# A change to a kernel

A Trainium2 kernel in raw Bass. Each change is traced through the code before it is run; then its result is given, and at the end why.

## The inputs

From the reference program:

~~~python
D_MODEL = 1024
BATCH = 1
SEQ = 512
DEPTH = 2
D_MIX = D_MODEL
HEAD_DIM = 64
H_FOX = 6
FOX_W = H_FOX * HEAD_DIM
CONV_GROUPS = 4
CONV_W = CONV_GROUPS * HEAD_DIM
CONV_K = 3
H_MLA = 6
Q_LORA = 256
KV_LORA = 256
QK_NOPE = 64
QK_ROPE = 32
V_DIM = 64
MLA_W = H_MLA * V_DIM
N_OUT_HEADS = D_MIX // HEAD_DIM
IN_W = 3 * FOX_W + H_FOX + 3 * CONV_W + Q_LORA + KV_LORA + QK_ROPE
ROPE_THETA = 10000.0
Q_BLOCK = 128
D_FF = 2816
N_EXPERTS = 8
TOP_K = 2
D_EXPERT = 3584
MOE_BLOCK = 128
N_DENSE = (DEPTH + 1) // 2
N_MOE = DEPTH // 2
ALPHA = (2 * DEPTH) ** 0.25
BETA = (8 * DEPTH) ** -0.25
LN_EPS = 1e-5
RMS_EPS = 1e-6
kernel_name = 'hybrid_fox_conv_mla_deepnorm_moe'
_drawn_inputs = setup_inputs
def setup_inputs(seed: int = 0) -> dict:
    key = jax.random.key(seed)
    ks = jax.random.split(key, 24)
    def nrm(k, shape, scale):
        return jax.random.normal(k, shape, jnp.float32) * scale
    return {
        'x': nrm(ks[0], (BATCH, SEQ, D_MODEL), 1.0),
        'c': nrm(ks[1], (BATCH, D_MODEL), 1.0),
        'w_mod': nrm(ks[2], (DEPTH, D_MODEL, 6 * D_MODEL), 0.3 * D_MODEL ** -0.5),
        'b_mod': nrm(ks[3], (DEPTH, 6 * D_MODEL), 0.02),
        'w_in': nrm(ks[4], (DEPTH, D_MODEL, IN_W), D_MODEL ** -0.5),
        'b_fgate': jnp.linspace(1.0, 5.0, H_FOX, dtype=jnp.float32)[None, :] + nrm(ks[5], (DEPTH, H_FOX), 0.1),
        'w_conv': nrm(ks[6], (DEPTH, CONV_K, CONV_W), CONV_K ** -0.5),
        'q_norm_g': 1.0 + nrm(ks[7], (DEPTH, Q_LORA), 0.02),
        'kv_norm_g': 1.0 + nrm(ks[8], (DEPTH, KV_LORA), 0.02),
        'w_uq': nrm(ks[9], (DEPTH, Q_LORA, H_MLA * (QK_NOPE + QK_ROPE)), Q_LORA ** -0.5),
        'w_ukv': nrm(ks[10], (DEPTH, KV_LORA, H_MLA * (QK_NOPE + V_DIM)), KV_LORA ** -0.5),
        'head_norm_g': 1.0 + nrm(ks[11], (DEPTH, D_MIX), 0.02),
        'w_o': nrm(ks[12], (DEPTH, D_MIX, D_MODEL), BETA * D_MIX ** -0.5),
        'ln1_g': 1.0 + nrm(ks[13], (DEPTH, D_MODEL), 0.02),
        'ln1_b': nrm(ks[14], (DEPTH, D_MODEL), 0.02),
        'ln2_g': 1.0 + nrm(ks[15], (DEPTH, D_MODEL), 0.02),
        'ln2_b': nrm(ks[16], (DEPTH, D_MODEL), 0.02),
        'ffn_w_gate': nrm(ks[17], (N_DENSE, D_MODEL, D_FF), D_MODEL ** -0.5),
        'ffn_w_up': nrm(ks[18], (N_DENSE, D_MODEL, D_FF), D_MODEL ** -0.5),
        'ffn_w_down': nrm(ks[19], (N_DENSE, D_FF, D_MODEL), BETA * D_FF ** -0.5),
        'router_w': nrm(ks[20], (N_MOE, D_MODEL, N_EXPERTS), D_MODEL ** -0.5),
        'exp_w_gate': nrm(ks[21], (N_MOE, N_EXPERTS, D_MODEL, D_EXPERT), D_MODEL ** -0.5),
        'exp_w_up': nrm(ks[22], (N_MOE, N_EXPERTS, D_MODEL, D_EXPERT), D_MODEL ** -0.5),
        'exp_w_down': nrm(ks[23], (N_MOE, N_EXPERTS, D_EXPERT, D_MODEL), BETA * D_EXPERT ** -0.5),
    }
def setup_inputs(seed=0):
    import zlib
    import numpy as np
    out = dict(_drawn_inputs(seed))
    spreads = {}
    factors = {'q_norm_g': 8.0, 'kv_norm_g': 5.372, 'head_norm_g': 4.138}
    for name, (base, spread) in spreads.items():
        noise = np.random.default_rng([zlib.crc32(name.encode()), seed]).standard_normal(out[name].shape)
        drawn = base * np.exp(spread * noise) if base else spread * noise
        out[name] = jnp.asarray(drawn.astype(out[name].dtype))
    for name, factor in factors.items():
        out[name] = (out[name] * factor).astype(out[name].dtype)
    return out
~~~

## The kernel

This version passes the check below. Parts that the changes do not touch are left out, as marked.

~~~python
import concourse.bass as bass
from concourse import mybir
from contextlib import ExitStack
P = 128
T, D = 512, 1024
TC, DC = T // P, D // P
NL = 2
HEADS, HD = 6, 64
KQ_MLA = 96
ROPE = 32
IN_W = 2470
FF, FE, NE = 2816, 3584, 8
# ... lines 13 to 18 left out
C_ID, C_ONE, C_TRI, C_STRI, C_MASK, C_COS, C_SIN, C_IOTA, C_REV, C_ROW, C_EPS = (
    0, 128, 256, 384, 512, 640, 704, 768, 1280, 1288, 1296)
C_W = 1300
RING = 6
# ... lines 23 to 30 left out
def program(nc, a, out, ybuf):
    fp32, f32r, i32, u32 = mybir.dt.float32, mybir.dt.float32r, mybir.dt.int32, mybir.dt.uint32
    ACT, ALU, AX = mybir.ActivationFunctionType, mybir.AluOpType, mybir.AxisListType
    ds = bass.ds
    MUL, ADD, SUB, MAX, MIN = ALU.mult, ALU.add, ALU.subtract, ALU.max, ALU.min
    ctx = ExitStack()
    with ctx:
        start = (nc.sbuf_base + 31) // 32 * 32
        used = [start]
        def at(name, shape, dt, offset=None):
            size = 4
            for n in shape[1:]:
                size *= n
            if offset is None:
                offset = used[0]
                used[0] += (size + 31) // 32 * 32
            return nc.alloc_sbuf_tensor_at(name, shape, dt, offset=offset)
        sems = {}
        def sem(name):
            if name not in sems:
                sems[name] = ctx.enter_context(nc.semaphore(name))
            return sems[name]
        X = at("X", [P, TC, D], fp32)
        XL = at("XL", [P, TC, D], f32r, start)
        HTH = at("HTH", [P, DC, T], f32r)
        hth_at = start + 16384
        HTL = at("HTL", [P, DC, T], f32r)
        htl_at = hth_at + 16384
        RAW = [at(f"RAW{i}", [P, UNIT], fp32) for i in range(RING)]
        WH = [at(f"WH{i}", [P, UNIT], f32r) for i in range(RING)]
# ... lines 61 to 67 stand in the diff
        CACT = at("CACT", [P, DC], fp32)
# ... lines 69 to 78 stand in the diff
        BNS = at("BNS", [P, 2, 12], fp32)
        MV = at("MV", [P, 2, 2], fp32)
        LNS = at("LNS", [P, 2, 2], fp32)
        RW = at("RW", [P, DC, NE], fp32)
        RWH = at("RWH", [P, DC, NE], f32r)
# ... lines 84 to 89 stand in the diff
        arena = used[0]
        QA = at("QA", [P, HEADS, TC, KQ_MLA], fp32)
        KA = at("KA", [P, HEADS, TC, KQ_MLA], fp32)
        VA = at("VA", [P, HEADS, TC, HD], fp32)
        zr_at = used[0]
        ZR = at("ZR", [P, TC, ZW], fp32)
        oa_at = used[0]
        OA = at("OA", [P, TC, 16, HD], fp32)
        assert used[0] <= nc.sbuf_usable_end, (used[0], nc.sbuf_usable_end)
        MACC = [at(f"MACC{i}", [P, D], fp32, oa_at + 4096 * i) for i in range(2)]
        MODW = [at(f"MODW{i}", [P, D], fp32, oa_at + 4096 * (2 + i)) for i in range(2)]
# ... lines 101 to 103 left out
        QT = [at(f"QT{i}", [P, T], fp32, hth_at + 8192 + 2048 * i) for i in range(2)]
        KT = [at(f"KT{i}", [P, T], fp32, hth_at + 12288 + 2048 * i) for i in range(2)]
        SQ = [at(f"SQ{i}", [P, TC, KQ_MLA], fp32, zr_at + 3072 * i) for i in range(2)]
        SK = [at(f"SK{i}", [P, TC, KQ_MLA], fp32, zr_at + 3072 * i + 1536) for i in range(2)]
        PR = [at(f"PR{i}", [P, T], fp32, zr_at + 6144 + 2048 * i) for i in range(2)]
        PTS = [at(f"PTS{i}", [P, T], fp32, zr_at + 10240 + 2048 * i) for i in range(2)]
        RTMP = at("RTMP", [P, 4, HEADS * TC * 16], fp32, zr_at + 14336)
        WCV = at("WCV", [P, 3, 256], fp32, oa_at + 8192)
        OSQ = at("OSQ", [P, TC, D], fp32, arena)
        ACC = at("ACC", [P, DC, T], fp32, arena)
        HAH = at("HAH", [P, 2, T], f32r, arena + 16384)
        HAL = at("HAL", [P, 2, T], f32r, arena + 20480)
# ... lines 116 to 122 stand in the diff
        assert arena + 45056 + 16384 <= nc.sbuf_usable_end
        PS = ctx.enter_context(nc.psum_tensor("PS", [P, 8, 512], fp32))
        w_in = a["w_in"].rearrange("l (k p) n -> l p k n", p=P)
        w_mod = a["w_mod"].rearrange("l (k p) n -> l p k n", p=P)
# ... lines 127 to 137 left out
        def load(eng, c, d6, src, k, n):
            if c >= RING:
                eng.wait_ge(split, c - RING + 1 + RING * d6)
            dst = RAW[c % RING][:, 0:k * n].rearrange("p (k n) -> p k n", k=k)
            eng.dma_start(dst, src).then_inc(raw_ready[c % RING], 16)
        def round_unit(eng, c, d6, n=UNIT):
# ... lines 144 to 148 left out
        def rest_unit(eng, c, d6, n=UNIT):
            s = c % RING
            eng.wait_ge(rounded, c + 1 + RING * d6)
            eng.tensor_tensor(WL[s][:, 0:n], RAW[s][:, 0:n], WH[s][:, 0:n].bitcast(fp32), SUB).then_inc(split, 1)
# ... lines 153 to 159 left out
        te_t, te_a, te_h, te_l = sem("te_transposed"), sem("te_scaled"), sem("te_rounded"), sem("te_split")
        TE = {}
        for l in range(NL):
            for j, (stage, _) in enumerate([("h1", 8), ("c", 4), ("o", 8), ("h2", 8)]):
                TE[stage, l] = 28 * l + [0, 8, 12, 20][j]
        TE_X = 28 * NL
        def te_scale(eng, m, md, bank, n, scale, bias=0.0):
            eng.wait_ge(te_t, m + 1 + md)
            if m >= 2:
                eng.wait_ge(te_l, m - 1 + md)
            eng.activation(TMP[:, m % 2, 0:n], PS[:, bank, 0:n], ACT.Identity, bias=bias, scale=scale).then_inc(te_a, 1)
        def te_split(eng, m, md, k, n):
            eng.wait_ge(te_a, m + 1 + md)
            eng.tensor_copy(HTH[:, k, 0:n], TMP[:, m % 2, 0:n]).then_inc(te_h, 1)
            eng.wait_ge(te_h, m + 1 + md)
            eng.tensor_tensor(HTL[:, k, 0:n], TMP[:, m % 2, 0:n], HTH[:, k, 0:n].bitcast(fp32), SUB).then_inc(te_l, 1)
        def te_transposes(eng, m, bank, srcs):
# ... lines 177 to 182 stand in the diff
        MOD_WHEN = {(0, 0): [2], (0, 1): [3], (0, 2): [4], (0, 3): [5], (0, 4): [6, 7],
                    (1, 0): [8], (1, 1): [9], (1, 2): [10], (1, 3): [11], (1, 4): []}
        def mod_bank(c, j):
            return ((c + 1) % 2) * 4 + (2 if c < 4 else j * 2)
        def mod_load(eng, q):
# ... lines 188 to 192 left out
            eng.dma_start(MACC[q % 2][0:1, :], a["b_mod"][l:l + 1, s * D:(s + 1) * D]).then_inc(macc_init, 16)
            for k in range(DC):
# ... lines 195 to 197 left out
                eng.dma_start(MODW[m % 2][:, :], w_mod[l, :, k, s * D:(s + 1) * D]).then_inc(modw_ready[m % 2], 16)
        def mod_sum(eng, q):
            eng.wait_ge(macc_init, 16 * (q + 1))
            for k in range(DC):
# ... lines 202 to 205 left out
                eng.scalar_tensor_tensor(out=MACC[q % 2][:, :], in0=MODW[m % 2][:, :], scalar=CACT[:, k:k + 1],
                                         in1=MACC[q % 2][:, :], op0=MUL, op1=ADD).then_inc(modw_used, 1)
# ... lines 208 to 227 left out
        def shift_col(l, j, k):
            return MODC[:, 4 * l + 2 * j, k:k + 1]
        def scale_col(l, j, k):
            return MODC[:, 4 * l + 2 * j + 1, k:k + 1]
# ... lines 232 to 240 left out
        osq, on_sum, on_sqrt, on_rd, on_done = (sem("on_" + s) for s in ("sq", "sum", "sqrt", "rd", "done"))
        ln_v, ln_s, ln_n, ln_x, lnr_load = (sem("ln_" + s) for s in ("var", "sqrt", "norm", "x", "rows"))
# ... lines 243 to 247 left out
        def stage_head(eng, hb, h, p, K, wait):
# ... lines 249 to 251 left out
            eng.tensor_copy(SK[p][:, :, 0:K], KA[:, ds(h, 1), :, 0:K]).then_inc(A["staged"], 1)
        def att_tq(eng, hb, p, K, first=False):
# ... lines 254 to 264 left out
        def att_score(eng, hb, i, p, K, first=False):
# ... lines 266 to 271 left out
        def att_tp(eng, hb, i, wait=True):
# ... lines 273 to 287 left out
        def att_pe(eng, l, g):
# ... lines 289 to 309 left out
            if g == 0:
                eng.wait_ge(gate_q, 2 * (l + 1))
                eng.wait_ge(te_l, TE["c", l] + 4)
# ... lines 313 to 323 left out
        def att_act(eng, l, g):
            K, b = (HD + 2, KQ_MLA)[g], ATT(l, g)
            def qev(hb, p):
                eng.wait_ge(A["tq"], hb + 1)
                eng.copy(QT[p][0:K, :], PS[0:K, 6, :]).then_inc(A["qev"], 1)
# ... lines 329 to 335 left out
            def pev(hb, i, wait=True):
# ... lines 337 to 340 left out
                eng.copy(PTS[i % 2][:, 0:n], PS[:, 4 + i % 2, 0:n]).then_inc(A["pev"], 1)
# ... lines 342 to 361 left out
        def att_dve(eng, l, g):
# ... lines 363 to 366 left out
            def soft(hb, i, p):
                eng.wait_ge(A["score"], 4 * hb + i + 1)
                diag = PS[:, i, i * P:(i + 1) * P]
                eng.tensor_tensor(diag, diag, CST[:, C_MASK:C_MASK + P], ADD).then_inc(A["mask"], 1)
# ... lines 371 to 409 left out
        def ln_dve(eng, n, src, ready, dst_last=None):
            def tail(i):
# ... lines 412 to 417 left out
                eng.tensor_tensor(X[:, i, :], X[:, i, :], LNR[:, 1, :], ADD).then_inc(ln_x, 1)
            for i in range(TC):
# ... lines 420 to 427 left out
                eng.scalar_tensor_tensor(out=X[:, i, :], in0=X[:, i, :], scalar=ALPHA, in1=t[:, :],
                                         op0=MUL, op1=ADD).then_inc(ln_bn, 1)
# ... lines 430 to 445 left out
        def ln_act(eng, n):
            for i in range(TC):
                m = 4 * n + i
                eng.wait_ge(ln_bn, 5 * m + 5)
                eng.activation(LNS[:, i % 2, 0:1], MV[:, i % 2, 1:2], ACT.Sqrt, bias=CST[:, C_EPS:C_EPS + 1]).then_inc(ln_s, 1)
                eng.wait_ge(ln_v, m + 1)
                eng.activation(X[:, i, :], X[:, i, :], ACT.Identity, bias=LNS[:, i % 2, 1:2],
                               scale=LNS[:, i % 2, 0:1]).then_inc(ln_n, 1)
        def ln_rows(eng, n):
# ... lines 455 to 459 left out
            else:
                eng.wait_ge(y_st, CLEARED + 16 * NE)
            for j, name in enumerate((f"ln{w + 1}_g", f"ln{w + 1}_b")):
                eng.dma_start(LNR[:, j, :], a[name][l:l + 1, :].to_broadcast([P, D])).then_inc(lnr_load, 16)
        silu_done, hm_done, hh_done, hl_done = (sem(s) for s in ("silu", "h_product", "h_rounded", "h_split"))
# ... lines 465 to 471 stand in the diff
            def unit(s, g, j):
                return s.base + 4 + j, s.G * s.e + g - 1
            def unit0(s, j):
                return s.base + j, s.G * s.e
            def last(s, j):
                return s.base + 4 + j, s.G * s.e + s.G - 1
# ... lines 478 to 484 stand in the diff
                for w in range(2):
                    for half in range(2):
                        c, d = units(2 * w + half)
                        if half == 0 and not first:
                            eng.wait_ge(hm_done if w else silu_done, sw.gb + g)
                        eng.wait_ge(split, used_at((c, d)))
                        s = c % RING
                        for fc in range(2):
                            for kk in range(4):
                                k, o = 4 * half + kk, kk * 256 + fc * P
                                for j, (wt, xt) in enumerate(((WH, xh), (WL, xh), (WH, xl))):
                                    ins = eng.matmul(PS[:, 2 * w + fc, 0:N], wt[s][:, o:o + P], xt[:, k, 0:N],
                                                     start=(k == 0 and j == 0), stop=(k == DC - 1 and j == 2))
                        ins.then_inc(unit_used, 1)
            def down(g, units):
                (c0, d0), (c1, d1) = units(4), units(5)
                eng.wait_ge(hl_done, sw.gb + g + 1)
                eng.wait_ge(split, used_at((c1, d1)))
                for dc in range(DC):
                    if small:
                        o = PS[:, 4 + dc // 2, dc % 2 * 256:dc % 2 * 256 + N]
                    else:
                        eng.wait_ge(dtaken, DC * (sw.gb + g) + DC + dc - 3)
# ... lines 508 to 520 left out
                else:
                    ins.then_inc(dpart, 1)
                    eng.wait_ge(dpart, DC * (sw.gb + g + 1))
                    eng.sem_inc(unit_used, 1)
            if small:
                for b in range(4):
                    ins = eng.matmul(PS[:, 4 + b, :], ZERO[:, 0:P], ZERO[:, :], start=True, stop=False,
                                     skip_group_check=True)
                ins.then_inc(dpart, DC * sw.G)
            gate_up(0, sw.unit0, True)
# ... lines 531 to 538 stand in the diff
            def body(g, first):
                for j in range(2):
                    round_unit(eng, *sw.unit(g, j))
                silu0(g - 1, first)
                for j in range(2, 4):
                    round_unit(eng, *sw.unit(g, j))
                if not first:
                    eng.wait_ge(unit_used, used_at(sw.unit(g - 1, 5)))
                rounded_h(g - 1)
                for j in range(4, 6):
                    round_unit(eng, *sw.unit(g, j))
            def silu0(g, first):
                if first:
                    eng.wait_ge(unit_used, used_at(sw.unit0(1)))
                else:
                    eng.wait_ge(hl_done, sw.gb + g)
                    eng.wait_ge(unit_used, used_at(sw.unit(g, 1)))
                eng.activation(SIL[:, :, 0:N], PS[:, 0:2, 0:N], ACT.Silu).then_inc(silu_done, 1)
            for j in range(4):
                round_unit(eng, *sw.unit0(j))
            body(1, True)
            with eng.Fori(2, sw.G) as g:
                body(g, False)
            silu0(sw.G - 1, False)
            eng.wait_ge(unit_used, used_at(sw.unit(sw.G - 1, 5)))
# ... lines 564 to 570 stand in the diff
                up = PS[:, 2:4, 0:N]
                eng.tensor_tensor(SIL[:, :, 0:N], SIL[:, :, 0:N], up, MUL).then_inc(hm_done, 1)
            def low_h(g):
                eng.wait_ge(hh_done, sw.gb + g + 1)
                eng.tensor_tensor(HAL[:, :, 0:N], SIL[:, :, 0:N], HAH[:, :, 0:N].bitcast(fp32), SUB).then_inc(hl_done, 1)
            def take_down(g, units):
                for dc in range(DC):
                    eng.wait_ge(dpart, DC * (sw.gb + g) + dc + 1)
                    eng.tensor_tensor(ACC[:, dc, 0:N], ACC[:, dc, 0:N], PS[:, 4 + dc % 4, 0:N], ADD).then_inc(dtaken, 1)
# ... lines 580 to 589 left out
            if not small:
                eng.memset(ACC[:, :, 0:N], 0.0).then_inc(dve_acc, 1)
                eng.wait_ge(dve_acc, sw.x + 1)
            for j in range(4):
                rest_unit(eng, *sw.unit0(j))
            body(1, True)
            with eng.Fori(2, sw.G) as g:
# ... lines 597 to 607 stand in the diff
                    ins = eng.tensor_copy(ACC[:, 2 * b:2 * b + 2, 0:N],
                                          PS[:, 4 + b, :].rearrange("p (a n) -> p a n", a=2)[:, :, 0:N])
                ins.then_inc(dtaken, DC * sw.G)
            else:
                take_down(sw.G - 1, None)
            if small:
                eng.sem_inc(dve_acc, 1)
            eng.wait_ge(dtaken, DC * (sw.gb + sw.G + 1))
            eng.sem_inc(acc_done, 1)
        dve_acc, ht_done = sem("acc_cleared"), sem("h_transposed")
        def narrow_pe(eng, sw):
            def gate_up(g, units, w, first):
                for half in range(2):
                    c, d = units(2 * w + half)
                    if half == 0 and not first:
                        eng.wait_ge(hm_done if w else silu_done, sw.gb + g)
# ... lines 624 to 631 left out
            def turn(g):
                eng.wait_ge(hm_done, sw.gb + g + 1)
# ... lines 634 to 636 left out
            def down(g, units):
                eng.wait_ge(hl_done, sw.gb + g + 1)
# ... lines 639 to 646 left out
            for b in range(2):
                ins = eng.matmul(PS[:, 4 + b, :], ZERO[:, 0:P], ZERO[:, :], start=True, stop=False,
                                 skip_group_check=True)
            ins.then_inc(dpart, DC * sw.G)
            for w in range(2):
                gate_up(0, sw.unit0, w, True)
            with eng.Fori(1, sw.G) as g:
                gate_up(g, lambda j: sw.unit(g, j), 0, False)
# ... lines 655 to 661 stand in the diff
            def silu(g, gate):
                eng.wait_ge(unit_used, gate)
                eng.activation(SIL[:, 0, 0:256], PS[:, 0, 0:256], ACT.Silu).then_inc(silu_done, 1)
            def rounded_h(g):
                eng.wait_ge(ht_done, sw.e * sw.G + g + 1)
                eng.activation(HAH[:, :, 0:P], PS[:, 1, 0:256].rearrange("p (f n) -> p f n", n=P), ACT.Copy).then_inc(hh_done, 1)
            def body(g, first):
                for j in range(2):
                    round_unit(eng, *sw.unit(g, j))
                if not first:
                    eng.wait_ge(hl_done, sw.gb + g - 1)
                silu(g - 1, used_at(sw.unit0(1) if first else sw.unit(g - 1, 1)))
                for j in range(2, 4):
                    round_unit(eng, *sw.unit(g, j))
                if not first:
                    eng.wait_ge(unit_used, used_at(sw.unit(g - 1, 5)))
                rounded_h(g - 1)
                for j in range(4, 6):
                    round_unit(eng, *sw.unit(g, j))
            for j in range(4):
                round_unit(eng, *sw.unit0(j))
            body(1, True)
            with eng.Fori(2, sw.G) as g:
# ... lines 685 to 694 stand in the diff
                eng.wait_ge(unit_used, up)
                eng.tensor_tensor(SIL[:, 0, 0:256], SIL[:, 0, 0:256], PS[:, 2, 0:256], MUL).then_inc(hm_done, 1)
            def low_h(g):
                eng.wait_ge(hh_done, sw.gb + g + 1)
                eng.tensor_tensor(HAL[:, :, 0:P], PS[:, 1, 0:256].rearrange("p (f n) -> p f n", n=P),
                                  HAH[:, :, 0:P].bitcast(fp32), SUB).then_inc(hl_done, 1)
            def body(g, first):
                for j in range(2):
                    rest_unit(eng, *sw.unit(g, j))
                product(g - 1, used_at(sw.unit0(3) if first else sw.unit(g - 1, 3)))
                for j in range(2, 4):
                    rest_unit(eng, *sw.unit(g, j))
                low_h(g - 1)
                for j in range(4, 6):
                    rest_unit(eng, *sw.unit(g, j))
            for j in range(4):
                rest_unit(eng, *sw.unit0(j))
# ... lines 712 to 721 stand in the diff
        def swi_load(eng, kind, sw):
            up, dn = up_w[kind], dn_w[kind]
            e = sw.e
            def gu(units, g):
                for w in range(2):
                    for half in range(2):
                        load(eng, *units(2 * w + half), up[w][:, ds(e * DC + 4 * half, 4), ds(g * 256, 256)], 4, 256)
            def dn_(units, g):
                for fc in range(2):
                    load(eng, *units(4 + fc), dn[:, ds(e * 2 * sw.G + 2 * g + fc, 1), :], 1, D)
            gu(sw.unit0, 0)
            with eng.Fori(1, sw.G) as g:
                gu(lambda j: sw.unit(g, j), g)
                dn_(lambda j: sw.unit(g, j), g - 1)
            dn_(lambda j: sw.last(j - 4), sw.G - 1)
        def by_width(eng, count, body, widths=WIDTHS):
# ... lines 738 to 752 left out
        def _(sp):
            sp.dma_start(CST[:, :], a["consts"]).then_inc(loads, 16)
            sp.dma_start(VROW[0:8, :], a["c"].rearrange("b (k p) -> (b k) p", p=P)).then_inc(loads, 16)
            sp.dma_start(VROW[8:12, :], a["q_norm_g"].rearrange("l (k p) -> (l k) p", p=P)).then_inc(loads, 16)
            sp.dma_start(VROW[12:16, :], a["kv_norm_g"].rearrange("l (k p) -> (l k) p", p=P)).then_inc(loads, 16)
            sp.dma_start(VROW[16:32, :], a["head_norm_g"].rearrange("l (k p) -> (l k) p", p=P)).then_inc(loads, 16)
            sp.dma_start(X[:, :, :], x_d).then_inc(loads, 16)
            for l in range(NL):
                sp.dma_start(BF[:, l, :], a["b_fgate"][l:l + 1, :].to_broadcast([P, HEADS])).then_inc(loads, 16)
            sp.dma_start(RW[:, :, :], a["router_w"][0].rearrange("(k p) e -> p k e", p=P)).then_inc(loads, 16)
            sp.wait_ge(modw_used, 12)
            for l in range(NL):
                b = BASE[l]
                for c in range(5):
                    n = win_cols(c)
                    for u in range(4):
                        load(sp, b + 4 * c + u, 0, w_in[l, :, 2 * u:2 * u + 2, 512 * c:512 * c + n], 2, n)
                for j, (w, o) in enumerate(((w_uq, 0), (w_uq, 480), (w_ukv, 0), (w_ukv, 512))):
# ... lines 771 to 776 stand in the diff
                else:
                    with sp.Fori(0, NE) as e:
                        swi_load(sp, 1, Swi(SWI_BASE[1], EXP_G, FFN_G, 1, e))
            for i in range(TC):
                sp.wait_ge(ln_x, 12 + i + 1)
                sp.dma_start(out_d[:, i, :], X[:, i, :]).then_inc(sem("out_stored"), 16)
            sp.wait_ge(sem("out_stored"), 16 * TC)
        @block.gpsimd
        def _(pool):
            step = [0]
            def link(ins):
                step[0] += 1
                ins.then_inc(pool_step, 1)
                pool.wait_ge(pool_step, step[0])
            mod_load(pool, 0)
            mod_load(pool, 1)
            for l in range(NL):
# ... lines 794 to 797 left out
                for c in range(5):
                    for q in MOD_WHEN[l, c]:
                        if l == 1:
                            pool.wait_ge(te_t, TE["o", 0] + 8)
# ... lines 802 to 834 left out
            for i in range(TC):
                if i >= 2:
                    pool.wait_ge(ln_bn, 5 * (12 + i - 2) + 1)
                else:
                    pool.wait_ge(y_t, 4 * NE)
# ... lines 840 to 844 left out
        def _(act):
            act.wait_ge(vrow_t, 1)
            act.activation(CACT[:, :], PS[:, 0, 0:DC], ACT.Silu).then_inc(y_out, 4)
            act.copy(VCOL[:, :], PS[:, 0, DC:32]).then_inc(vcol, 1)
            for l in range(NL):
# ... lines 850 to 857 left out
                def z_take(c):
                    for i in range(TC):
                        bank = c % 2 * 4 + i
                        act.wait_ge(unit_used, b + 4 * c + 4)
                        src = PS[:, bank, :]
# ... lines 863 to 887 left out
                act.activation(FG[:, 2, :], FG[:, 2, :], ACT.Ln, bias=1.0).then_inc(gate_l, 1)
# ... lines 889 to 894 left out
                act.activation(SS[:, 0, 0:8], SS[:, 0, 0:8], ACT.Sqrt, bias=CST[:, C_EPS + 1:C_EPS + 2],
                               scale=1.0 / 256).then_inc(rstd_s, 1)
# ... lines 897 to 902 left out
                for j in range(4):
                    for i in range(TC):
                        act.wait_ge(unit_used, b + 20 + j + 1)
                        src = PS[:, j % 2 * 4 + i, :]
# ... lines 907 to 926 left out
                act.activation(SS[:, 1, :], SS[:, 1, :], ACT.Sqrt, bias=CST[:, C_EPS + 1:C_EPS + 2],
                               scale=1.0 / HD).then_inc(on_sqrt, 1)
                for k in range(DC):
                    g = VCOL[:, 8 + 8 * l + O_ORDER[k]:8 + 8 * l + O_ORDER[k] + 1]
                    te_scale(act, TE["o", l] + k, 0, k, T, g)
                for n in range(30, 32):
                    round_unit(act, b + n, 0)
                ln_act(act, 2 * l)
# ... lines 935 to 956 stand in the diff
                    else:
                        act.wait_ge(y_t, 4 * e + sb + 1)
                    if sb == 0:
                        act.wait_ge(y_st, CLEARED + 16 * e)
                    ins = act.copy(YT[:, sb, 0:512], PS[:, 4 + sb % 2 * 2, :])
                    ins.then_inc(y_out, 1 if sb < blocks - 1 else 5 - blocks)
                act.wait_ge(sem("y_out_dve"), 4 * e + 8)
                act.wait_ge(y_out, 4 * e + 8)
                yv = ybuf.rearrange("(b p) d -> p b d", p=P)
                act.dma_start(yv[:, ds(4 * e, blocks), :], YT[:, 0:blocks, :]).then_inc(y_st, 16)
            expert(act, body)
            ln_act(act, 3)
            act.wait_ge(y_st, CLEARED + 16 * NE)
        @block.vector
        def _(dv):
            def link(ins):
                steps["dve"] += 1
                ins.then_inc(dve, 1)
                dv.wait_ge(dve, steps["dve"])
            dv.memset(ZERO[:, :].bitcast(fp32), 0.0).then_inc(zero_done, 1)
            dv.sem_inc(dtaken, DC)
# ... lines 978 to 982 left out
            for l in range(NL):
# ... lines 984 to 1004 left out
                dv.scalar_tensor_tensor(out=FG[:, 3, :], in0=FG[:, 0, :], scalar=0.0, in1=FG[:, 2, :],
                                        op0=MIN, op1=SUB).then_inc(gate_f, 1)
# ... lines 1007 to 1015 left out
                dv.tensor_tensor(KRO[:, :, 16:32], kt[2], kt[3], ADD).then_inc(kr_done, 1)
# ... lines 1017 to 1039 left out
                dv.tensor_tensor(q1, rt[0], rt[1], SUB).then_inc(rope_done, 1)
                dv.tensor_tensor(q2, rt[2], rt[3], ADD).then_inc(rope_done, 1)
                dv.wait_ge(A["staged"], ATT(l, 1))
                dv.tensor_copy(KA[:, :, :, 64:96], KRO[:, :, :].unsqueeze(1).to_broadcast([P, HEADS, TC, ROPE])).then_inc(rope_done, 1)
# ... lines 1044 to 1046 left out
                for i in range(TC):
                    dv.wait_ge(osq, 4 * l + i + 1)
                    dv.tensor_reduce(SS[:, 1, 16 * i:16 * i + 16], OSQ[:, i, :].rearrange("p (h d) -> p h d", d=HD),
                                     AX.X, ADD).then_inc(on_sum, 1)
# ... lines 1051 to 1053 left out
                for i in range(TC):
                    dv.tensor_tensor(OA[:, i, :, :], OA[:, i, :, :],
                                     SS[:, 1, 16 * i:16 * i + 16].unsqueeze(2).to_broadcast([P, 16, HD]), MUL).then_inc(on_done, 1)
# ... lines 1057 to 1066 left out
            dv.tensor_tensor(RWL[:, :, :], RW[:, :, :], RWH[:, :, :].bitcast(fp32), SUB).then_inc(sem("router_split"), 1)
            v8 = [RT8[:, j, :].rearrange("p (i e) -> p i e", e=NE) for j in range(10)]
# ... lines 1069 to 1075 left out
            for c in range(2):
                link(dv.tensor_reduce(v1[c], v8[0], AX.X, MAX))
                link(dv.tensor_tensor(v8[1], v8[0], b1(c), ALU.is_equal))
                link(dv.tensor_tensor(v8[1], v8[1], rev, MUL))
                link(dv.tensor_reduce(v1[2], v8[1], AX.X, MAX))
                link(dv.tensor_tensor(v8[3 + c], b1(2), rev, ALU.is_equal))
                if c == 0:
                    link(dv.scalar_tensor_tensor(out=RT8[:, 0, :], in0=RT8[:, 3, :], scalar=-3.0 * BIG, in1=RT8[:, 0, :],
                                                 op0=MUL, op1=ADD))
            dv.tensor_tensor(v1[4], v1[1], v1[0], SUB).then_inc(sem("route_diff"), 1)
            dv.tensor_tensor(RT8[:, 5, :], RT8[:, 3, :], RT8[:, 4, :], ADD).then_inc(sem("chosen"), 1)
            dv.wait_ge(sem("route_exp"), 1)
            link(dv.tensor_scalar(v1[6], v1[5], 1.0, None, ADD))
            link(dv.reciprocal(v1[6], v1[6]))
            link(dv.tensor_tensor(v1[7], v1[5], v1[6], MUL))
            dv.wait_ge(sem("places"), 1)
# ... lines 1092 to 1098 stand in the diff
                link(dv.tensor_reduce(v1[2], v8[8], AX.X, ADD))
                link(dv.tensor_copy(ROWI[:, c, :], v1[2]))
# ... lines 1101 to 1115 stand in the diff
                    else:
                        dv.wait_ge(y_t, 4 * e + sb + 1)
                    if sb == 0:
                        dv.wait_ge(y_st, CLEARED + 16 * e)
                    ins = dv.tensor_copy(YT[:, sb, 512:1024], PS[:, 5 + sb % 2 * 2, :])
                    ins.then_inc(sem("y_out_dve"), 1 if sb < blocks - 1 else 5 - blocks)
# ... lines 1122 to 1124 left out
            link(dv.tensor_tensor(X[:, :, :], XH[:, :, :].bitcast(fp32), XL[:, :, :].bitcast(fp32), ADD))
            def ready(i):
                dv.wait_ge(sem(f"y_back{i % 2}"), 32 * (i // 2 + 1))
                y0, y1 = YG[i % 2]
                link(dv.tensor_scalar(y0[:, :], y0[:, :], RT1[:, 6, i:i + 1], None, MUL))
                link(dv.scalar_tensor_tensor(out=y0[:, :], in0=y1[:, :], scalar=RT1[:, 7, i:i + 1], in1=y0[:, :],
# ... lines 1131 to 1133 left out
        def _(pe):
            pe.wait_ge(loads, 16 * 9)
            pe.transpose(PS[:, 0, 0:32], VROW[:, :], CST[0:32, C_ID:C_ID + 32]).then_inc(vrow_t, 1)
# ... lines 1137 to 1139 left out
            for l in range(NL):
# ... lines 1141 to 1151 left out
                pe.wait_ge(te_l, TE["h1", l] + 8)
# ... lines 1153 to 1208 left out
                pe.wait_ge(te_l, TE["o", l] + 8)
# ... lines 1210 to 1224 left out
                pe.wait_ge(te_l, TE["h2", l] + 8)
                if l == 0:
                    swi_pe(pe, Swi(SWI_BASE[0], FFN_G, 0, 0), T)
            pe.wait_ge(sem("router_split"), 1)
            for i in range(TC):
                for k in range(DC):
                    for j, (ht, wt) in enumerate(((HTH, RWH), (HTH, RWL), (HTL, RWH))):
                        ins = pe.matmul(PS[:, 0, i * NE:(i + 1) * NE], ht[:, k, i * P:(i + 1) * P], wt[:, k, :],
# ... lines 1233 to 1235 left out
            for i in range(TC + 1):
                for j in range(min(i + 1, TC)):
                    w = CST[:, C_STRI:C_STRI + P] if j == i else ones
                    ins = pe.matmul(PS[:, 1, i * NE:(i + 1) * NE], w, RT8[:, 5, j * NE:(j + 1) * NE],
                                    start=(j == 0), stop=(j == min(i, TC - 1)))
# ... lines 1241 to 1267 stand in the diff
                        pe.wait_ge(sem("y_out_dve"), 4 * e + sb + 3)
                    for k in range(DC):
                        ins = pe.transpose(PS[:, 4 + sb % 2 * 2 + k // 4, k % 4 * P:(k % 4 + 1) * P],
                                           ACC[:, k, sb * P:(sb + 1) * P], ident)
                    ins.then_inc(y_t, 1 if sb < blocks - 1 else 5 - blocks)
# ... lines 1273 to 1295 left out
def kernel(**inputs):
# ... lines 1297 to 1307 left out
    ybuf = nc.dram_tensor("expert_rows", (NE * T, D), mb.dt.float32, kind="Internal").ap()
    program(nc, aps, out, ybuf)
    return run(nc, [arrays], core_ids=[0]).results[0]["out"]
~~~

## The check

Each version is built for the chip and then run in the instruction-level simulator with its race detector on. The run must end, and the outputs must be finite and agree with the reference within bounds. A version can fail by a data race, a semaphore race, a deadlock, NaN or inf, wrong values, a read of memory that it has not written, or a refusal by the build. The simulator fills memory that was never written with NaN and refuses most reads of bytes that still belong to an earlier tile. The race detector takes semaphore waits and drains, with what follows from them, as order. Queue order serves between TensorE's matmuls and transposes, except in the row-tile case below; on another engine it does not order a compute instruction's write after an earlier compute instruction's read, whatever the distance. It also counts as data races, when nothing orders them, two engines on one PSUM bank and 32-partition quadrant, reads included; two matmuls from different row tiles of one tiling mode into one bank and quadrant; and two Pool instructions in which different Q7 cores both read or both write the same 16 partitions, the cores being counted from each operand's start partition. A wait on an engine's compute instruction covers its earlier compute instructions. Most reads of SBUF or PSUM bytes last written under another tensor's name are refused, padding included.

## Change 1, to the kernel above

~~~diff
--- before.py
+++ after.py
@@ -61,7 +61,9 @@
         WL = [at(f"WL{i}", [P, UNIT], f32r) for i in range(RING)]
         CST = at("CST", [P, C_W], fp32)
         TMP = at("TMP", [P, 2, T], fp32)
+        xg_at = used[0]
         GB = at("GB", [P, 2, D], fp32)
+        XG = at("XG", [P, D], fp32, xg_at)
         ident = CST[:, C_ID:C_ID + P]
         ones = CST[:, C_ONE:C_ONE + P]
         VROW = at("VROW", [32, P], fp32)
@@ -69,10 +71,13 @@
         VCOL = at("VCOL", [P, 24], fp32)
         MODC = at("MODC", [P, 2 * NL * 2, DC], fp32)
         BF = at("BF", [P, NL, HEADS], fp32)
+        sel_at = used[0]
         FG = at("FG", [P, 4, TC * HEADS], fp32)
         SS = at("SS", [P, 2, 64], fp32)
         KRO = at("KRO", [P, TC, ROPE], fp32)
         RTK = at("RTK", [P, 4, 64], fp32)
+        SEL = at("SEL", [P, TC, P], f32r, sel_at)
+        assert used[0] - sel_at >= 4 * TC * P
         NM = at("NM", [P, 2, TC], fp32)
         RSUM = at("RSUM", [P, 2, TC], fp32)
         RD = at("RD", [P, 2, TC], fp32)
@@ -84,6 +89,7 @@
         RWL = at("RWL", [P, DC, NE], f32r)
         RT8 = at("RT8", [P, 10, TC * NE], fp32)
         RT1 = at("RT1", [P, 8, TC], fp32)
+        PLACE = at("PLACE", [P, TC, NE + 1], fp32)
         CNT = at("CNT", [P, NE], i32)
         ROWI = at("ROWI", [P, 2, TC], u32)
         ZERO = at("ZERO", [P, 512], f32r)
@@ -116,7 +122,6 @@
         SIL = at("SIL", [P, 2, T], fp32, arena + 24576)
         LT = [at(f"LT{i}", [P, D], fp32, arena + 16384 + 4096 * i) for i in range(2)]
         LNR = at("LNR", [P, 2, D], fp32, arena + 24576)
-        SEL = at("SEL", [P, TC, T], f32r, arena + 16384)
         YT = at("YT", [P, TC, D], fp32, arena + 28672)
         XH = at("XH", [P, TC, D], f32r, arena + 45056)
         YG = [[at(f"YG{i}{j}", [P, D], fp32, arena + 8192 * i + 4096 * j) for j in range(2)] for i in range(2)]
@@ -177,6 +182,54 @@
             for i, s in enumerate(srcs):
                 ins = eng.transpose(PS[:, bank, i * P:(i + 1) * P], s, ident)
             ins.then_inc(te_t, 1)
+        sel_done, gathered, xg_a, xg_v = (sem(s) for s in ("selected", "rows_gathered", "rows_out_act", "rows_out_dve"))
+        def block_select(eng, e, j):
+            eng.wait_ge(gathered, 4 * e + j)
+            for i in range(TC):
+                ins = eng.tensor_scalar(SEL[:, i, :], CST[:, C_IOTA + j * P:C_IOTA + (j + 1) * P],
+                                        PLACE[:, i, ds(e, 1)], None, ALU.is_equal)
+            ins.then_inc(sel_done, 1)
+        def block_gather(eng, e, j, bank):
+            eng.wait_ge(sel_done, 4 * e + j + 1)
+            for h in range(2):
+                for i in range(TC):
+                    for z, xt in enumerate((XH, XL)):
+                        ins = eng.matmul(PS[:, bank + h, :], SEL[:, i, :], xt[:, i, h * 512:(h + 1) * 512],
+                                         start=(i == 0 and z == 0), stop=(i == TC - 1 and z == 1))
+            ins.then_inc(gathered, 1)
+        def block_rows(eng, e, j, bank, h):
+            eng.wait_ge(gathered, 4 * e + j + 1)
+            eng.wait_ge(te_t, TE_X + 2 * (4 * e + j))
+            dst, src = XG[:, h * 512:(h + 1) * 512], PS[:, bank + h, :]
+            (eng.copy(dst, src) if h == 0 else eng.tensor_copy(dst, src)).then_inc(xg_v if h else xg_a, 1)
+        def block_turn(eng, e, j, bank):
+            for h, done in enumerate((xg_a, xg_v)):
+                eng.wait_ge(done, 4 * e + j + 1)
+                for k in range(4):
+                    ins = eng.transpose(PS[:, bank + h, k * P:(k + 1) * P], XG[:, (4 * h + k) * P:(4 * h + k + 1) * P], ident)
+                ins.then_inc(te_t, 1)
+        def block_scale(eng, e, j, bank):
+            for h in range(2):
+                m = TE_X + 2 * (4 * e + j) + h
+                eng.wait_ge(te_t, m + 1)
+                eng.wait_ge(te_l, m - 1)
+                for k in range(4):
+                    ins = eng.activation(TMP[:, h, k * P:(k + 1) * P], PS[:, bank + h, k * P:(k + 1) * P], ACT.Identity,
+                                         bias=shift_col(1, 1, 4 * h + k), scale=scale_col(1, 1, 4 * h + k))
+                ins.then_inc(te_a, 1)
+        def block_split(eng, e, j):
+            for h in range(2):
+                m = TE_X + 2 * (4 * e + j) + h
+                hi, lo = (z[:, 4 * h:4 * h + 4, j * P:(j + 1) * P] for z in (HTH, HTL))
+                t = TMP[:, h, :].rearrange("p (k n) -> p k n", n=P)
+                eng.wait_ge(te_a, m + 1)
+                eng.tensor_copy(hi, t).then_inc(te_h, 1)
+                eng.wait_ge(te_h, m + 1)
+                eng.tensor_tensor(lo, t, hi.bitcast(fp32), SUB).then_inc(te_l, 1)
+        def no_blocks(eng, n, *sems_steps):
+            if n:
+                for s, k in sems_steps:
+                    eng.sem_inc(s, k * n)
         modw_ready = [sem("modw_ready0"), sem("modw_ready1")]
         modw_used, macc_init, macc_zero = sem("modw_used"), sem("macc_init"), sem("macc_zero")
         mod_red, mod_out = sem("mod_reduced"), sem("mod_out")
@@ -465,7 +518,7 @@
         dpart, dtaken, acc_done = sem("down_part"), sem("down_taken"), sem("acc_done")
         y_t, y_out, y_st = sem("y_transposed"), sem("y_out"), sem("y_stored")
         CLEARED = 16 * 4
-        sel_done, zero_done = sem("sel_done"), sem("zero_done")
+        zero_done = sem("zero_done")
         class Swi:
             def __init__(s, base, G, gb, x, e=0):
                 s.base, s.G, s.gb, s.x, s.e = base, G, gb + G * e, x + e, e
@@ -478,7 +531,7 @@
         def used_at(c_d):
             c, d = c_d
             return c + 1 + RING * d
-        def swi_pe(eng, sw, N):
+        def swi_pe(eng, sw, N, next_block=lambda sw: None):
             small = N <= 256
             xh, xl = HTH, HTL
             def gate_up(g, units, first):
@@ -531,8 +584,9 @@
             with eng.Fori(1, sw.G) as g:
                 gate_up(g, lambda j: sw.unit(g, j), False)
                 down(g - 1, lambda j: sw.unit(g, j))
+            next_block(sw)
             down(sw.G - 1, lambda j: sw.last(j - 4))
-        def swi_act(eng, sw, N):
+        def swi_act(eng, sw, N, next_block=lambda sw: None):
             def rounded_h(g):
                 eng.wait_ge(hm_done, sw.gb + g + 1)
                 eng.activation(HAH[:, :, 0:N], SIL[:, :, 0:N], ACT.Copy).then_inc(hh_done, 1)
@@ -564,7 +618,8 @@
             rounded_h(sw.G - 1)
             for j in range(2):
                 round_unit(eng, *sw.last(j))
-        def swi_dve(eng, sw, N):
+            next_block(sw)
+        def swi_dve(eng, sw, N, next_select=lambda sw: None, next_block=lambda sw: None):
             small = N <= 256
             def product(g):
                 eng.wait_ge(silu_done, sw.gb + g + 1)
@@ -597,11 +652,13 @@
                 body(g, False)
             if not small:
                 take_down(sw.G - 2, None)
+            next_select(sw)
             eng.wait_ge(unit_used, used_at(sw.unit(sw.G - 1, 3)))
             product(sw.G - 1)
             for j in range(2):
                 rest_unit(eng, *sw.last(j))
             low_h(sw.G - 1)
+            next_block(sw)
             if small:
                 eng.wait_ge(unit_used, used_at(sw.last(1)))
                 for b in range(4):
@@ -655,7 +712,9 @@
                 turn(g - 1)
                 gate_up(g, lambda j: sw.unit(g, j), 1, False)
                 down(g - 1, lambda j: sw.unit(g, j))
+            block_gather(eng, sw.e + 1, 0, 6)
             turn(sw.G - 1)
+            block_turn(eng, sw.e + 1, 0, 6)
             down(sw.G - 1, lambda j: sw.last(j - 4))
             eng.sem_inc(y_t, 4)
         def narrow_act(eng, sw):
@@ -685,10 +744,12 @@
                 body(g, False)
             eng.wait_ge(hl_done, sw.gb + sw.G - 1)
             silu(sw.G - 1, used_at(sw.unit(sw.G - 1, 1)))
+            block_rows(eng, sw.e + 1, 0, 6, 0)
             eng.wait_ge(unit_used, used_at(sw.unit(sw.G - 1, 5)))
             rounded_h(sw.G - 1)
             for j in range(2):
                 round_unit(eng, *sw.last(j))
+            block_scale(eng, sw.e + 1, 0, 6)
         def narrow_dve(eng, sw):
             def product(g, up):
                 eng.wait_ge(silu_done, sw.gb + g + 1)
@@ -712,10 +773,13 @@
             body(1, True)
             with eng.Fori(2, sw.G) as g:
                 body(g, False)
+            block_select(eng, sw.e + 1, 0)
             product(sw.G - 1, used_at(sw.unit(sw.G - 1, 3)))
+            block_rows(eng, sw.e + 1, 0, 6, 1)
             low_h(sw.G - 1)
             for j in range(2):
                 rest_unit(eng, *sw.last(j))
+            block_split(eng, sw.e + 1, 0)
             eng.sem_inc(dve_acc, 1)
             eng.sem_inc(dtaken, DC * sw.G)
             eng.sem_inc(acc_done, 1)
@@ -771,6 +835,12 @@
                     load(sp, b + 20 + j, 0, w[l, :, :, o:o + UP_COLS[j]], 2, UP_COLS[j])
                 for half in range(2):
                     for u in range(4):
+                        if l == 0 and half == 1 and u == 2:
+                            sp.wait_ge(zero_done, 1)
+                            for q in range(4):
+                                rows = ybuf.rearrange("(q p r) d -> q p (r d)", q=4, p=P)[q].rearrange("p (r d) -> p r d", d=512)
+                                sp.dma_start(rows, ZERO[:, :].bitcast(fp32).unsqueeze(1).to_broadcast([P, 16, 512])
+                                             ).then_inc(y_st, 16)
                         load(sp, b + 24 + 4 * half + u, 0, w_o[l, :, O_CHUNKS[u], half * 512:(half + 1) * 512], 2, 512)
                 if l == 0:
                     swi_load(sp, 0, Swi(SWI_BASE[0], FFN_G, 0, 0))
@@ -935,22 +1005,27 @@
                 for k in range(DC):
                     te_scale(act, TE["h2", l] + k, 0, k, T, scale_col(l, 1, k), shift_col(l, 1, k))
                 if l == 0:
-                    act.wait_ge(zero_done, 1)
-                    for q in range(4):
-                        rows = ybuf.rearrange("(q p r) d -> q p (r d)", q=4, p=P)[q].rearrange("p (r d) -> p r d", d=512)
-                        act.dma_start(rows, ZERO[:, :].bitcast(fp32).unsqueeze(1).to_broadcast([P, 16, 512])
-                                       ).then_inc(y_st, 16)
                     swi_act(act, Swi(SWI_BASE[0], FFN_G, 0, 0), T)
             act.activation(RWH[:, :, :], RW[:, :, :], ACT.Copy).then_inc(sem("router_rounded"), 1)
             act.wait_ge(sem("route_diff"), 1)
             act.activation(RT1[:, 5, :], RT1[:, 4, :], ACT.Exp).then_inc(sem("route_exp"), 1)
             act.wait_ge(routed, 2)
             act.wait_ge(y_st, CLEARED)
+            block_rows(act, 0, 0, 6, 0)
+            block_scale(act, 0, 0, 6)
+            def next_block(sw):
+                block_rows(act, sw.e + 1, 0, 0, 0)
+                block_scale(act, sw.e + 1, 0, 0)
             def body(sw, e, N):
-                for k in range(DC):
-                    te_scale(act, TE_X + k, DC * e, k % 4, N, scale_col(1, 1, k), shift_col(1, 1, k))
                 blocks = (N + P - 1) // P
-                (narrow_act if N == P else swi_act)(*((act, sw) if N == P else (act, sw, N)))
+                for j in range(1, blocks):
+                    block_rows(act, e, j, 2, 0)
+                    block_scale(act, e, j, 2)
+                no_blocks(act, 4 - blocks, (xg_a, 1), (te_a, 2))
+                if N == P:
+                    narrow_act(act, sw)
+                else:
+                    swi_act(act, sw, N, next_block)
                 for sb in range(blocks):
                     if N == P:
                         act.wait_ge(unit_used, used_at(sw.last(1)))
@@ -1092,7 +1167,8 @@
             dv.tensor_copy(CNT[:, :], PS[:, 1, 32:40]).then_inc(routed, 1)
             link(dv.tensor_copy(RT8[:, 6, :], PS[:, 1, 0:32]))
             link(dv.scalar_tensor_tensor(out=RT8[:, 7, :], in0=RT8[:, 6, :], scalar=1.0, in1=RT8[:, 5, :], op0=ADD, op1=MUL))
-            link(dv.tensor_scalar(RT8[:, 7, :], RT8[:, 7, :], -1.0, None, ADD))
+            dv.memset(PLACE[:, :, NE:NE + 1], -1.0)
+            link(dv.tensor_scalar(PLACE[:, :, 0:NE], v8[7], -1.0, None, ADD))
             link(dv.tensor_tensor(v8[6], v8[6], row0, ADD))
             for c in range(2):
                 link(dv.tensor_tensor(RT8[:, 8, :], RT8[:, 6, :], RT8[:, 3 + c, :], MUL))
@@ -1101,15 +1177,23 @@
             link(dv.tensor_copy(XH[:, :, :], X[:, :, :]))
             link(dv.tensor_tensor(XL[:, :, :], X[:, :, :], XH[:, :, :].bitcast(fp32), SUB))
             dv.sem_inc(routed, 1)
-            iota = CST[:, C_IOTA:C_IOTA + T]
+            block_select(dv, 0, 0)
+            block_rows(dv, 0, 0, 6, 1)
+            block_split(dv, 0, 0)
+            def next_block(sw):
+                block_rows(dv, sw.e + 1, 0, 0, 1)
+                block_split(dv, sw.e + 1, 0)
             def body(sw, e, N):
-                for i in range(TC):
-                    ins = dv.tensor_scalar(SEL[:, i, 0:N], iota[:, 0:N], v8[7][:, i, ds(e, 1)], None, ALU.is_equal)
-                ins.then_inc(sel_done, 1)
-                for k in range(DC):
-                    te_split(dv, TE_X + k, DC * e, k, N)
                 blocks = (N + P - 1) // P
-                (narrow_dve if N == P else swi_dve)(*((dv, sw) if N == P else (dv, sw, N)))
+                for j in range(1, blocks):
+                    block_select(dv, e, j)
+                    block_rows(dv, e, j, 2, 1)
+                    block_split(dv, e, j)
+                no_blocks(dv, 4 - blocks, (sel_done, 1), (xg_v, 1), (te_h, 2), (te_l, 2))
+                if N == P:
+                    narrow_dve(dv, sw)
+                else:
+                    swi_dve(dv, sw, N, lambda sw: block_select(dv, sw.e + 1, 0), next_block)
                 for sb in range(blocks):
                     if N == P:
                         dv.wait_ge(unit_used, used_at(sw.last(1)))
@@ -1241,27 +1325,30 @@
             ins.then_inc(sem("places"), 1)
             pe.wait_ge(zero_done, 1)
             pe.wait_ge(routed, 2)
+            block_gather(pe, 0, 0, 6)
+            block_turn(pe, 0, 0, 6)
+            def next_block(sw):
+                pe.wait_ge(hm_done, sw.gb + sw.G)
+                block_gather(pe, sw.e + 1, 0, 0)
+                block_turn(pe, sw.e + 1, 0, 0)
             def body(sw, e, N):
-                pe.wait_ge(sel_done, e + 1)
-                for k in range(DC):
-                    if k >= 4:
-                        pe.wait_ge(te_a, TE_X + DC * e + k - 3)
-                    for i in range(TC):
-                        for j, xt in enumerate((XH, XL)):
-                            ins = pe.matmul(PS[:, k % 4, 0:N], xt[:, i, k * P:(k + 1) * P], SEL[:, i, 0:N],
-                                            start=(i == 0 and j == 0), stop=(i == TC - 1 and j == 1))
-                    ins.then_inc(te_t, 1)
+                blocks = (N + P - 1) // P
+                for j in range(1, blocks):
+                    if j > 1:
+                        pe.wait_ge(te_a, TE_X + 2 * (4 * e + j))
+                    block_gather(pe, e, j, 2)
+                    block_turn(pe, e, j, 2)
+                no_blocks(pe, 4 - blocks, (gathered, 1), (te_t, 2))
                 if N > P:
                     pe.sem_inc(ht_done, EXP_G)
                 pe.wait_ge(y_out, 4 * e + 4)
                 pe.wait_ge(sem("y_out_dve"), 4 * e + 4)
-                pe.wait_ge(te_l, TE_X + DC * e + DC)
+                pe.wait_ge(te_l, TE_X + 8 * e + 8)
                 if N == P:
                     narrow_pe(pe, sw)
                     return
-                swi_pe(pe, sw, N)
+                swi_pe(pe, sw, N, next_block)
                 pe.wait_ge(acc_done, e + 2)
-                blocks = (N + P - 1) // P
                 for sb in range(blocks):
                     if sb >= 2:
                         pe.wait_ge(y_out, 4 * e + sb + 3)
~~~

### Trace

1. Hunks in order.
- `XG` [P, D] is laid over the first 4096 bytes of `GB`.
- `SEL` shrinks to [P, TC, P] and moves over `FG`, `SS`, `KRO`, `RTK`.
- `PLACE` [P, TC, NE+1] is new (144 bytes), and the old arena `SEL` goes.
- New helpers `block_select`, `block_gather`, `block_rows`, `block_turn`, `block_scale`, `block_split`, `no_blocks`, with semaphores `sel_done`, `gathered`, `xg_a`, `xg_v`, and four steps per expert.
- `swi_*` gain `next_block`/`next_select` hooks on banks 0 and 1.
- `narrow_*` prepare expert `e+1` on banks 6 and 7.
- Clearing `ybuf` moves from ACT to SP.
- ACT, DVE and PE bodies run blocks 1.. on banks 2 and 3, then `no_blocks` pads the counts. TE counts become 8 per expert, two per block.

2. Aliases. `FG` takes 4*24*4 = 384 bytes, `SS` 512, `KRO` 512, `RTK` 1024, in all 2432. `SEL` needs 4*128*4 = 2048, so the assert holds. Those names serve the attention stages, and the first `SEL` write follows the route chain. `SEL` and `XG` are each written whole under their own names before PE reads them. `XG` covers only `GB[:, 0, :]`. Whether the last layer norm reads that half lies in lines left out. Growth in SBUF is 144 bytes.

3. `PLACE`. The `memset` of column 8 has no increment, but the next DVE instruction is `link`ed, and a wait on it covers the memset. For e = 7, `ds(e + 1, 1)` picks column 8, inside NE+1 = 9, with value -1. Iota never equals -1, so `SEL` is zero and finite. No out-of-bounds read.

4. Arithmetic. `SEL[:, i, :]` is [token, slot] and stationary; `xt[:, i, h*512:...]` is moving with 512 columns, exactly one bank. The product is slots by features, accumulated over 4*2 = 8 matmuls. The transpose of `XG` block 4h+k gives feature chunk 4h+k, scaled by the `shift_col`/`scale_col` of the same chunk and split into `HTH[:, 4h:4h+4, jP:...]`. Indices agree. All operands are SBUF or PSUM on PE, ACT and DVE, which is legal; PSUM writes are fp32.

5. PSUM banks within a block. ACT reads bank+0 and DVE bank+1. The turn waits `xg_a` before writing bank+0 and `xg_v` before bank+1. Block j > 1 waits `te_a >= TE_X + 2*(4e+j)`, so the scales of block j-1 have read banks 2 and 3. In the wide path, `pe.wait_ge(hm_done, sw.gb + sw.G)` frees banks 0 and 1 after Silu. Later `te_l >= TE_X + 8e + 8` protects them from the next gate_up. In the narrow path the y transposes of a previous wide expert used banks 4 to 7, and `y_out`/`y_out_dve` are waited before. Closed.

6. Does the early split overwrite `HTH` still in use? The PE hook stands after `gate_up(G-1)`, and ACT waits `te_t` from transposes behind those matmuls. The Trainium skill (TensorE page) has matmuls complete in program order. DVE waits `te_a` behind that. Closed. `TMP[:, h]`: m = 56 + even + h, so the parity is h, and `te_l >= m-1` means split m-2 is done.

7. Totals for an expert with blocks = 2, e = 0. `gathered`: 1 from the prologue, 2 after block 1, +2 gives 4. The next `block_select` waits 4*1 + 0 = 4. `te_t`: 56, 58 after block 0, 60 after block 1, +4 gives 64 = TE_X + 8. The next `block_rows` waits 64. Totals balance, so no deadlock from a count that falls short.

8. Can a padding increment arrive before the real ones it stands behind? `no_blocks` uses `eng.sem_inc`. The PSUM page of the Trainium skill says that a semaphore operation is a sequencer instruction which waits only for dispatch of earlier ones, so it can fire while a matmul is in flight. The passing code honours this: `ins.then_inc(dpart, 1)`, `eng.wait_ge(dpart, ...)`, then `eng.sem_inc(unit_used, 1)`; likewise `wait_ge(dtaken, ...)` before `sem_inc(acc_done, 1)`. For `y_out` and `y_out_dve`, and for `y_t` in the wide path, the padding rides on the last instruction, `5-blocks`.

9. `gathered` and `sel_done`. Before PE pads `gathered` it has run `block_turn`, which waits `xg_a` and `xg_v`, both behind the real `gathered` count. `sel_done` is padded after DVE has waited `gathered`. `xg_a` is padded after ACT has waited `te_t`, and `xg_v` after DVE has waited `te_a`. These close.

10. `te_t`. PE, e = 0, blocks = 2: `block_turn(pe, 0, 1, 2)` issues 4 transposes with +1, 4 more with +1, and at once `no_blocks(pe, 2, (gathered, 1), (te_t, 2))` adds 4. Nothing waits on the transposes between. `te_t` was 58. If the padding lands first it reads 62. ACT's `block_scale(act, 0, 1, 2)` waits 58+1 = 59 and 58+2 = 60; both are met by 62 with the transposes unfinished. ACT would then read banks 2 and 3 while PE writes them. No other wait shields ACT, since `te_l >= m-1` concerns older splits.

11. `te_a`, same expert: ACT's h = 1 activations are followed at once by `sem_inc(te_a, 4)`. DVE waits `te_a >= 60` for h = 1. Before it the count can be 59 from h = 0; padding makes it 63 with the h = 1 activation still running. DVE then reads `TMP[:, 1]` early. The same hole.

12. blocks = 1: for e = 0 the prologue `block_turn(pe, 0, 0, 6)` is followed, apart from the width branch, by `sem_inc(te_t, 6)` while ACT waits 57 and 58. The left-out `by_width` may wait there on something. After a narrow expert, PE passes only `down` (waiting `hl_done`, which DVE raises before `block_split`) before it pads, so that does not order it either. After a wide one, `acc_done` follows DVE's split and closes it. Only blocks = 4 needs no padding. With 512*2/8 = 128 rows on average, widths below 512 are the normal case.

13. `te_l` padding: PE waits only the full TE_X + 8e + 8, needing all increments. ACT's next wait, TE_X + 8e + 7, can lack only the h = 1 split, whose buffer it does not touch. Closed.

14. `ybuf` clear on SP: `zero_done` is waited, four increments of 16 make 64 = `CLEARED`, and ACT waits for it before its first store. Closed. The final `X` write over `XL` follows DVE's wait for the e = 8 gather.

15. Ranking. Values, banks and totals hold up. The weak point is `no_blocks` on `te_t` and `te_a`: the waits of the last real block can be met by an unordered `sem_inc` instead of the transposes or activations. It arises on the first expert of fewer than four blocks. The forecast is a semaphore race; the resulting data race is its consequence. The doubt left is whether the checker treats `sem_inc` as following the engine's earlier instructions.

Verdict before the run: it fails with a semaphore race (chance of passing: 30 in 100).

### Result

The version failed with a semaphore race.

~~~text
SemaphoreRace: PE (I-12465) increments semaphore 109:te_transposed from 58 to 64 and is not ordered after Activation (I-2353)'s wait for it >= 57, which can be met by PE (I-12438) (incremented it to 57) and also by this update: on hardware the wait may pass after either.
~~~

## Trying a fix

Step 12 found this: PE's 58-to-64 update is the six-count padding of `te_t`, unordered against Activation's wait for 57 in `block_scale`. Step 11's `te_a` has the same hole. `no_blocks` must first wait for its own engine's real counts; there, one rule mends every padded semaphore.

~~~diff
--- before.py
+++ after.py
@@ -227,7 +227,8 @@
                 eng.wait_ge(te_h, m + 1)
                 eng.tensor_tensor(lo, t, hi.bitcast(fp32), SUB).then_inc(te_l, 1)
-        def no_blocks(eng, n, *sems_steps):
+        def no_blocks(eng, e, n, *sems_steps):
             if n:
                 for s, k in sems_steps:
+                    eng.wait_ge(s, (TE_X if k == 2 else 0) + k * (4 * e + (4 - n)))
                     eng.sem_inc(s, k * n)
         modw_ready = [sem("modw_ready0"), sem("modw_ready1")]
@@ -1022,5 +1023,5 @@
                     block_rows(act, e, j, 2, 0)
                     block_scale(act, e, j, 2)
-                no_blocks(act, 4 - blocks, (xg_a, 1), (te_a, 2))
+                no_blocks(act, e, 4 - blocks, (xg_a, 1), (te_a, 2))
                 if N == P:
                     narrow_act(act, sw)
@@ -1190,5 +1191,5 @@
                     block_rows(dv, e, j, 2, 1)
                     block_split(dv, e, j)
-                no_blocks(dv, 4 - blocks, (sel_done, 1), (xg_v, 1), (te_h, 2), (te_l, 2))
+                no_blocks(dv, e, 4 - blocks, (sel_done, 1), (xg_v, 1), (te_h, 2), (te_l, 2))
                 if N == P:
                     narrow_dve(dv, sw)
@@ -1339,5 +1340,5 @@
                     block_gather(pe, e, j, 2)
                     block_turn(pe, e, j, 2)
-                no_blocks(pe, 4 - blocks, (gathered, 1), (te_t, 2))
+                no_blocks(pe, e, 4 - blocks, (gathered, 1), (te_t, 2))
                 if N > P:
                     pe.sem_inc(ht_done, EXP_G)
~~~

Each padding now follows the real increments on its semaphore: for e = 0 and one block, PE waits `te_t` >= 58 before adding six. Every awaited count comes from the waiting engine's earlier instructions, so no cycle arises, and the totals per expert stay four and eight. The new thresholds must match the bases, `TE_X` or zero, which they do. The larger risk is a second fault hidden behind the first, such as the half of `GB` under `XG`. Chance of passing: 77 in 100.

The patched version passed the check.

The run confirms that padding held behind the real counts removes the race; the patched version was not run on a chip. The patch cures the fault and keeps the fixed counts and the early preparation. Some of its waits are redundant: by steps 9 and 13, `gathered`, `sel_done`, `xg_a`, `xg_v` and `te_l` were closed, and `block_split` already waits on `te_h`. No run tested the `te_a` wait alone.

## Why change 1 failed

For a wait for at least a count, an increment that it did not count is safe when ordered after the wait, or after the increments that it counted. The padding of `te_t` was ordered after neither. The Trainium skill's PSUM page gives the mechanism, as step 8 says.

Before the change, each expert made its counts with eight real `ins.then_inc(te_t, 1)`, so nothing was padded there.

A chip could be harmed: ACT could read banks 6 and 7 before or while PE writes them, giving stale data or a bank collision.

The trace in hindsight. Steps 8 and 12 decided it. Step 12's open doubt, that left-out `by_width` "may wait there on something", is settled: no order was found. The doubt in step 15, whether the checker orders `sem_inc` after earlier engine instructions, is settled too: it does not by queue order alone, and a wait supplies the order.

Step 2, "Growth in SBUF is 144 bytes": `PLACE` holds 144, but `at` rounds it to 160.

Step 15, "It arises on the first expert of fewer than four blocks", is too wide: by step 12 itself, one block after a wide expert is closed by `acc_done`.

Steps 10 and 11 recount correctly. The message does not report those two cases, and the patched version puts the same wait before both paddings. Step 2 left the later use of `GB` to left-out lines.

To carry over. When a change pads a semaphore with a standalone `sem_inc` to keep fixed counts per iteration, check, for each wait that the padding could help to meet without being needed for it, that the padding is ordered after that wait or after the real increments that the wait counted, including those made in a prologue or by the previous iteration. A wait for the real count on the padding engine is one way to do it. Matching totals do not show this.
